# A change to a kernel

A Trainium2 kernel in raw Bass. Each change is traced through the code before it is run; then its result is given, and at the end why.

## The inputs

From the reference program:

~~~python
D_MODEL = 1024
BATCH = 1
SEQ = 256
DEPTH = 1
D_RNN = 1344
RNN_BLOCKS = 16
RNN_BLOCK_W = D_RNN // RNN_BLOCKS
RNN_CONV_W = 4
LRU_C = 8.0
N_HEADS = 16
N_KV = 4
HEAD_DIM = 64
GROUP = N_HEADS // N_KV
CMP_LEN = 32
CMP_STRIDE = 16
CMP_HIDDEN = 128
SEL_LEN = 64
N_SELECT = 16
WINDOW = 512
Q_BLOCK = 64
D_FF = 3 * D_MODEL
FFN_CONV_W = 3
EPS = 1e-6
NEG = -1e30
FORCE = 1e6
DEPTH_2 = 2
N_MIXERS = 4
N_HEADS_2 = D_MODEL // HEAD_DIM
ROPE_THETA = 10000.0
RMS_EPS = 1e-6
NEG_INF = -1e30
ATTN_QBLOCK = 128
MOBA_BLOCK = 256
MOBA_TOPK = 3
MOBA_QCHUNK = 32
MLA_HEADS = N_HEADS_2
MLA_Q_LORA = 3 * D_MODEL // 8
MLA_KV_LORA = D_MODEL // 4
MLA_NOPE = HEAD_DIM
MLA_ROPE = HEAD_DIM // 2
MLA_V = HEAD_DIM
DIL_GROUPS = ((128, 1), (512, 4), (2048, 16))
DIL_HEADS = N_HEADS_2
DIL_BLOCK = 128
SB_HEADS = N_HEADS_2
SB_QBLOCK = 128
D_FF_2 = ((8 * D_MODEL // 3 + 255) // 256) * 256
CONV_WIDTH = 3
_drawn_inputs = setup_inputs
def setup_inputs(seed=0):
    out = dict(first_inputs(seed))
    for name, value in second_inputs(seed + 1).items():
        if name != "x":
            out[name + "_2"] = value
    return out
def setup_inputs(seed=0):
    import zlib
    import numpy as np
    out = dict(_drawn_inputs(seed))
    spreads = {}
    factors = {'norm1_g': 5.21,
     'rg_b_a': 8.0,
     'rg_b_x': 8.0,
     'q_norm_g': 8.0,
     'k_cmp_norm_g': 8.0,
     'k_slc_norm_g': 8.0,
     'k_win_norm_g': 8.0,
     'cmp_pe_k': 8.0,
     'norm2_g': 3.007,
     'ffn_conv_b': 2.933,
     'norm_mix_2': 6.633,
     'norm_ffn_2': 3.029,
     'norm_final_2': 2.842,
     'b_q_norm_2': 8.0,
     'b_kv_norm_2': 8.0,
     'ffn_conv_b_2': 4.299}
    for name, (base, spread) in spreads.items():
        noise = np.random.default_rng([zlib.crc32(name.encode()), seed]).standard_normal(out[name].shape)
        drawn = base * np.exp(spread * noise) if base else spread * noise
        out[name] = jnp.asarray(drawn.astype(out[name].dtype))
    for name, factor in factors.items():
        out[name] = (out[name] * factor).astype(out[name].dtype)
    return out
~~~

## The kernel

This version passes the check below. Parts that the changes do not touch are left out, as marked.

~~~python
from contextlib import ExitStack
import numpy as np
import concourse.bass as bass
from concourse import mybir
F32 = mybir.dt.float32
F32R = mybir.dt.float32r
BF16 = mybir.dt.bfloat16
ALU = mybir.AluOpType
ACT = mybir.ActivationFunctionType
AX = mybir.AxisListType
P = 128
S = 256
TT = S // P
D = 1024
DT = D // P
D_RNN, RNN_BLOCKS = 1344, 16
BW = D_RNN // RNN_BLOCKS
RT = -(-D_RNN // P)
LRU_C = 8.0
NH, NKV, HD = 16, 4, 64
KVW = NKV * HD
CL, CS = 32, 16
NC = (S - CL) // CS + 1
FF0, FF2 = 3072, 2816
QL, KVL, ROPE = 384, 256, 32
EPS = 1e-6
NEG = -1e30
RAW = 3
LATE = 3
RING = 6
WIN = 124
BODY = 6
# ... lines 33 to 47 left out
BASE, N_CHUNKS = {}, 0
for _name, _n in STAGES:
# ... lines 50 to 58 stand in the diff
         ("ln2", 5)]
AT, N_SMALL = {}, 0
# ... lines 61 to 68 stand in the diff
    TILE0[_name] = len(TILE_OWNER)
# ... lines 70 to 80 left out
def build(nc, weight_stream, small_in, x_in, out):
    with ExitStack() as ctx:
        def sb(name, shape, dt=F32):
            return ctx.enter_context(nc.sbuf_tensor(name, shape, dt))
        def sem(name):
            return ctx.enter_context(nc.semaphore(name))
# ... lines 87 to 89 left out
        small = sb("small", [P, N_SMALL])
        x = sb("x", [P, DT, S])
        h_high = sb("h_high", [P, DT, S], F32R)
        h_low = sb("h_low", [P, DT, S], F32R)
# ... lines 94 to 97 left out
        rstd = sb("rstd", [P, S])
        stats = sb("stats", [P, 464])
        arena = sb("arena", [P, 22904])
        bank = [ctx.enter_context(nc.psum_tensor(f"bank{i}", [P, 512], F32)) for i in range(8)]
        acc = bank[4:8]
        def par(name, a=0, n=None):
            at, size = AT[name]
            return small[:, at + a:at + (size if n is None else a + n)]
        def tiles(at, n, w=S):
            return arena[:, at:at + n * w].rearrange("p (k t) -> p k t", t=w)
        ident = par("ident")
        blk2 = par("blk2")
        ones = par("ones", 0, 1)
# ... lines 111 to 114 left out
        gelu_gate = tiles(0, RT)
# ... lines 116 to 122 left out
        rx_scaled = tiles(8448, 2)
# ... lines 124 to 130 left out
        v0 = arena[:, 20224:21248].rearrange("p (b t c) -> p b t c", b=2, t=TT)
# ... lines 132 to 135 left out
        o0 = arena[:, 2048:4096].rearrange("p (t h d) -> p t h d", t=TT, h=NH)
        merge = tiles(4096, 16)
        cmp_p = arena[:, 8192:9216].rearrange("p (t h c) -> p t h c", t=TT, h=NH)
        probs0 = tiles(9216, 3, 384)
        probs_t0 = tiles(10368, 2, 384)
# ... lines 141 to 152 left out
        q2 = tiles(0, NH)
# ... lines 154 to 158 left out
        c_raw = tiles(14336, 6)
# ... lines 160 to 162 left out
        rope_b2 = tiles(19456, 2, 512)
# ... lines 164 to 188 left out
        chunk_loaded = [sem(f"chunk_loaded{i}") for i in range(RAW)]
# ... lines 190 to 195 stand in the diff
        consts_ready = sem("consts_ready")
        zeros_ready = sem("zeros_ready")
        fill_done = sem("fill_done")
        dve_step = sem("dve_step")
# ... lines 200 to 245 left out
        o_read = sem("o_read")
# ... lines 247 to 250 left out
        cmp_copied = sem("cmp_copied")
# ... lines 252 to 257 stand in the diff
        rope_done = sem("rope_done")
# ... lines 259 to 287 left out
        def tile_read(eng, stage, i):
            who, n = TILE_OWNER[TILE0[stage] + i]
            eng.wait_ge(tile_free[who], n)
# ... lines 291 to 348 left out
        def _(pe):
            mm = nc.tensor.matmul
            def split_product(out_ap, c, col, high, low, start, stop):
                wh = w_high[:, c % RING, col:col + P]
                wl = w_low[:, c % RING, col:col + P]
                mm(out_ap, wh, high, start=start, stop=False, skip_group_check=True)
                mm(out_ap, wh, low, start=False, stop=False, skip_group_check=True)
                return mm(out_ap, wl, high, start=False, stop=stop, skip_group_check=True)
# ... lines 357 to 362 left out
            def chunk_here(c, turn=0):
                pe.wait_ge(low_ready, turn + c + 1)
# ... lines 365 to 369 left out
            def column_tiles(stage, high, low, h_wait=None, after=None):
                for i in range(SIZE[stage]):
                    c = BASE[stage] + i
                    chunk_here(c)
                    b = tile_bank(TILE0[stage] + i)
                    for k in range(DT):
                        if i == 0 and h_wait:
                            h_wait(k)
                        last = split_product(b[:, 0:S], c, k * P, high[:, k, :], low[:, k, :],
                                             k == 0, k == DT - 1)
                    last.then_inc(chunk_used, 1)
                    if after:
                        after(i)
# ... lines 383 to 409 left out
            def norm_sums(n):
# ... lines 411 to 415 left out
                if n in (0, 2):
                    for t in range(TT):
                        for k in range(2):
# ... lines 419 to 425 stand in the diff
                    b = bank[h % 3]
# ... lines 427 to 431 left out
                def turn(h):
                    pe.wait_ge(probs_ready, NH * n + h + 1)
                    if h >= 2:
                        pe.wait_ge(probs_copied, NH * n + h - 1)
                    for j in range(3):
                        ins = nc.tensor.transpose(bank[3 + h % 2][:, j * P:(j + 1) * P],
                                                  probs[:, h % 3, j * P:(j + 1) * P], ident)
                    ins.then_inc(probs_turned, 1)
                def values(h):
                    pe.wait_ge(probs_copied, NH * n + h + 1)
                    g = h // 4
                    if h % 4 == 0 and g >= 2:
                        pe.wait_ge(o_read, 4 * n + g - 1)
                    b = bank[5 + g % 2]
                    pt = probs_t[:, h % 2, :]
                    at = (h % 4) * HD
                    mm(b[:, at:at + HD], pt[:, 0:P], v(h, 0), start=True, stop=True)
# ... lines 449 to 461 stand in the diff
# ... lines 462 to 467 left out
            def feed_forward(n, acc_use):
# ... lines 469 to 495 left out
                for j in range(2 + 2 * turns, blocks):
                    c = base + 3 * j - 1
# ... lines 498 to 508 stand in the diff
                c = BASE["w1"] + j // 4
# ... lines 510 to 535 left out
            column_tiles("rx", h_high, h_low, after=compression)
# ... lines 537 to 610 left out
            for t in range(TT):
                for g in range(NKV):
                    ins = mm(bank[3 + 2 * t + g // 2][:, (g % 2) * 256:(g % 2 + 1) * 256],
# ... lines 614 to 625 stand in the diff
            feed_forward(0, ACC_FFN0)
            def turn_rope(e):
# ... lines 628 to 630 left out
                if e >= 2:
                    pe.wait_ge(rope_done, e - 1)
# ... lines 633 to 659 left out
            column_tiles("c2", h_high, h_low,
                         lambda k: pe.wait_ge(h_low_ready, H_N[4] + k // 2 + 1) if k % 2 == 0 else None,
                         after=lambda i: norm_sums(4) if i == 0 else None)
            pe.wait_ge(std_ready, 5)
            pe.wait_ge(c_sq_ready, 1)
            for which, (a, b) in enumerate(((0, 3), (3, 5))):
                for t in range(TT):
                    for e in range(a, b):
# ... lines 668 to 675 stand in the diff
                    ins = mm(acc[1 + which][:, t * P:(t + 1) * P],
# ... lines 677 to 680 left out
                b = tile_bank(TILE0["uq"] + h)
# ... lines 682 to 692 left out
            for m in range(8):
                b = tile_bank(TILE0["uk"] + m)
                for k in range(2):
# ... lines 696 to 699 left out
                    ins = split_product(b[:, 0:S], c, n % 8 * P, h_high[:, 3 + k, :], h_low[:, 3 + k, :],
# ... lines 701 to 713 stand in the diff
                for t in range(TT):
                    for half in range(2):
                        ins = moving_product(acc[2 * t + half][:, :], c, half * 512, 512,
                                             h_high[:, 3 + k, t * P:(t + 1) * P],
                                             h_low[:, 3 + k, t * P:(t + 1) * P], k == 0, k == 1)
# ... lines 719 to 724 stand in the diff
# ... lines 725 to 730 left out
        def _(act):
            fn = nc.scalar.activation
            def split_high(c, i=None):
                if c >= N_CHUNKS:
                    return
                turn, turn_dma = (0, 0) if i is None else (BODY * i, 16 * (BODY // RAW) * i)
                act.wait_ge(chunk_loaded[c % RAW], turn_dma + 16 * (c // RAW + 1))
                if c >= RING:
                    act.wait_ge(chunk_used, turn + c - RING + 1)
                fn(w_high[:, c % RING, :], w_raw[:, c % RAW, :], ACT.Copy).then_inc(high_ready, 1)
            def stage(name, post, count=None):
                for i in range(count or SIZE[name]):
                    c = BASE[name] + i
# ... lines 744 to 749 stand in the diff
# ... lines 750 to 753 left out
            def read_acc(p, ap, scale=1.0):
                fn(ap, acc[p][:, :], ACT.Identity, scale=scale).then_inc(acc_read, 1)
            def norm(n):
                if n == 0:
                    act.wait_ge(x_loaded, 16)
                for p in range(4):
                    if n:
                        act.wait_ge(acc_read, 4 * ACC_OF_NORM[n] + p + 1)
                    if n == 1 and p >= 2:
                        acc_bank_done(act, n, 3)
                    if n < 6:
                        for k in (2 * p, 2 * p + 1):
                            ins = fn(h_high[:, k, :], x[:, k, :], ACT.Identity, scale=par("norm", n * DT + k, 1))
                        ins.then_inc(h_high_ready, 1)
                    fn(pieces(squares, p), pieces(x, p), ACT.Square).then_inc(x_squared, 1)
            def roots(n):
                act.wait_ge(sumsq_ready, n + 1)
                ins = fn(rstd[:, :], acc[0][:, 0:S], ACT.Sqrt, bias=eps_col, scale=1.0 / D)
# ... lines 772 to 779 stand in the diff
                    b = bank[h % 3]
                    fn(probs[:, h % 3, 0:P], b[:, 0:P], ACT.Exp, bias=neg_max[:, h, 0:1],
# ... lines 782 to 787 stand in the diff
                    fn(r_high[:, m, :], bank[m][:, 0:S], ACT.Copy).then_inc(r_high_ready, 1)
            def feed_forward(n):
# ... lines 790 to 817 left out
                with act.Fori(0, turns) as i:
                    for q in range(2):
# ... lines 820 to 838 stand in the diff
                for j in range(2):
                    rows = slice(HD * j, HD * (j + 1))
# ... lines 841 to 847 stand in the diff
                if i == 4:
# ... lines 849 to 855 stand in the diff
                fn(cmp_ht[0:HD, :], acc[2][0:HD, 0:P], ACT.Gelu_apprx_tanh)
                fn(cmp_ht[HD:WIN, :], acc[2][HD:WIN, P:2 * P], ACT.Gelu_apprx_tanh).then_inc(cmp_ht_ready, 1)
# ... lines 858 to 861 left out
            def rx(i):
                tile_read(act, "rx", i)
# ... lines 864 to 867 left out
                if i == 1:
                    act.wait_ge(cmp_ht_turned, 1)
                    fn(cmp_hid[:, 0:60], acc[3][:, 0:60], ACT.Copy)
                    fn(cmp_hid[:, 60:120], acc[3][:, HD:HD + 60], ACT.Copy).then_inc(cmp_hid_ready, 1)
                if i == 4:
                    act.wait_ge(cmp_kv_ready, 1)
                    fn(cmp_kraw, acc[0][:, 0:60], ACT.Identity, scale=par("hg", 1, 1))
                    fn(cmp_ksq, acc[0][:, 0:60], ACT.Square).then_inc(cmp_sq_ready, 1)
                if i == 6:
# ... lines 877 to 883 stand in the diff
                freed(fn(dst[:, m, :], tile("lru", t), ACT.Sigmoid, bias=par(bias, m, 1)))
            lru_posts(act, split_high, lru_gate)
            stage("v", lambda i: None)
            def v_and_gates(i):
# ... lines 888 to 890 left out
                for t in range(TT):
                    fn(stats[:, 200 + 48 * t:248 + 48 * t], acc[2 + t][:, 0:3 * NH],
                       ACT.Sigmoid, scale=rstd_col[:, t:t + 1]).then_inc(acc_read, 1)
            stage("g", v_and_gates)
            def heads(e):
                act.wait_ge(heads_scaled, e + 1)
                fn(head_sq[:, e % 2, :], head_sq[:, e % 2, :], ACT.Square).then_inc(head_sq_ready, 1)
                if e < RT:
# ... lines 899 to 906 stand in the diff
               scale=1.0 / HD).then_inc(head_std_ready, 1)
            fn(head_std[:, :, 4:12, :], head_sumsq[:, :, 4:12, :], ACT.Sqrt, bias=eps64_col).then_inc(head_std_ready, 1)
            act.wait_ge(var_ready, RT)
# ... lines 910 to 917 left out
# ... lines 918 to 930 stand in the diff
            stage("ao", merged)
# ... lines 932 to 956 left out
            def latents(e):
                tile_read(act, "c2", e)
                if e < 5:
# ... lines 960 to 966 stand in the diff
                         bias=eps_col, scale=1.0 / n)
            ins.then_inc(c_std_ready, 1)
            for e in range(5):
                act.wait_ge(c_normed, e + 1)
                fn(h_high[:, e, :], c_norm[:, e, :], ACT.Copy).then_inc(h_high_ready, 1)
# ... lines 972 to 975 left out
                    freed(fn(q2[:, at, :], tile("uq", at), ACT.Copy, scale=(HD + ROPE) ** -0.5))
# ... lines 977 to 982 left out
                        ins = fn(k2[0:HD, 2 * m + j, :], tile("uk", m)[HD * j:HD * (j + 1), :], ACT.Copy)
# ... lines 984 to 1000 left out
        def _(dve):
# ... lines 1002 to 1007 left out
            def link(ins):
                dve.wait_ge(dve_step, mark(ins))
            def split_low(c, i=None):
                if c >= N_CHUNKS:
                    return
# ... lines 1013 to 1025 stand in the diff
            def tile(name, i):
# ... lines 1027 to 1030 left out
            def norm(n):
# ... lines 1032 to 1039 left out
                            ins = v.scalar_tensor_tensor(h_low[:, k, :], x[:, k, :], par("norm", n * DT + k, 1),
                                                         f(h_high[:, k, :]), ALU.mult, ALU.subtract)
# ... lines 1042 to 1046 left out
                v.tensor_tensor(pieces(squares, 0), pieces(squares, 0), pieces(squares, 2),
                                ALU.add).then_inc(squares_ready, 1)
            def inverse_roots(n):
                dve.wait_ge(std_ready, n + 1)
                if n in (0, 2):
                    v.reciprocal(rstd_col, std_col)
                v.reciprocal(rstd[:, :], rstd[:, :]).then_inc(rstd_ready, 1)
                dve.wait_ge(rstd_ready, n + 1)
# ... lines 1055 to 1061 stand in the diff
                    v.tensor_reduce(neg_max[:, h, 0:1], b[:, 0:P], AX.X, ALU.max, negate=True)
                    v.tensor_reduce(neg_max[:, h, 1:2], b[:, P:3 * P], AX.X, ALU.max, negate=True).then_inc(max_ready, 1)
                def copy_turned(h):
                    dve.wait_ge(probs_turned, NH * n + h + 1)
                    if h >= 2:
                        dve.wait_ge(pv_done, NH * n + h - 1)
                    v.tensor_copy(probs_t[:, h % 2, :], bank[3 + h % 2][:, 0:3 * P]).then_inc(probs_copied, 1)
                def output(g):
# ... lines 1070 to 1077 left out
                    if branch is None:
                        v.tensor_tensor(dst, src, wide, ALU.mult).then_inc(o_read, 1)
                    else:
# ... lines 1081 to 1090 stand in the diff
                for m in range(DT):
                    low(r_low[:, m, :], bank[m][:, 0:S], r_high[:, m, :], r_high_ready, R_O[n] + m + 1, r_low_ready)
            def feed_forward(n):
# ... lines 1094 to 1130 left out
                with dve.Fori(0, turns) as i:
                    for q in range(2):
# ... lines 1133 to 1144 stand in the diff
            link(v.reciprocal(s, s2))
# ... lines 1146 to 1151 left out
            link(v.tensor_scalar(s, par("lam"), -1.0, 0.0, ALU.mult, ALU.max))
            link(v.scalar_tensor_tensor(t, t, 2.0, s, ALU.mult, ALU.add))
# ... lines 1154 to 1160 stand in the diff
                dst = windows.rearrange("p (j n) -> p j n", n=WIN)[:, :, HD * which:HD * which + 60]
                dst = dst.rearrange("p j (c g) -> p g j c", g=NKV)
                pos = par(("pek", "pev")[which]).unsqueeze(2).to_broadcast([P, CL // 2, NC])
                for g in range(NKV):
                    pairs = kv2[:, 4 * which + g, :].rearrange("p (n j) -> p j n", j=2)[:, 0, :]
                    for half in range(2):
                        src = pairs[:, 8 * half:8 * half + 8 * NC].rearrange("p (c j) -> p j c", j=8)
                        at = slice(8 * half, 8 * half + 8)
# ... lines 1169 to 1186 stand in the diff
                    ins = v.scalar_tensor_tensor(conv[:, i, back:S], b[:, 0:S - back], par("rcw", (3 - back) * RT + i, 1),
# ... lines 1188 to 1208 left out
                if i == 10:
                    dve.wait_ge(cmp_spread, 1)
                    for j in range(2):
# ... lines 1212 to 1218 stand in the diff
                if gate == 1:
# ... lines 1220 to 1229 left out
            def lru_step(e):
                if e < RT:
                    dve.wait_ge(decay_ready, e + 1)
                    squared.append(mark(v.tensor_tensor(conv[:, e, :], decay[:, e, :], decay[:, e, :], ALU.mult)))
                if e >= 1:
                    variance(e - 1)
            def heads(e):
                if e >= 2:
                    dve.wait_ge(head_sumsq_done, e - 1)
                name, i = ("k", e) if e < 4 else ("q", e - 4)
                scaled(head_sq[:, e % 2, :], name, i)
                tile_read(dve, name, i)
                if e < 4:
                    if e == 0:
                        dve.wait_ge(zeros_ready, 1)
                    branch, g = e // 2, 2 * (e % 2)
                    for j in range(2):
                        rows = slice(HD * j, HD * (j + 1))
                        ins = v.tensor_scalar(k0[rows, branch, j, g + j, :], head_sq[rows, e % 2, :],
                                              par("hg", 2 + branch, 1)[rows, :], None, ALU.mult)
# ... lines 1250 to 1258 stand in the diff
            dve.wait_ge(dve_step, inputs_marked[0])
# ... lines 1260 to 1309 left out
                ins = v.scalar_tensor_tensor(weights_o[:, t, :], cmp_max[:, t, :], par("rowok", t, 1),
                                             nsa_gate[:, t, :, 0], ALU.mult, ALU.mult)
            link(ins)
            for t in range(TT):
                dve.wait_ge(cmp_pv, t + 1)
                for half in range(2):
                    v.tensor_tensor(o0[:, t, 8 * half:8 * half + 8, :],
                                    bank[3 + 2 * t + half][:, :].rearrange("p (h d) -> p h d", h=8),
# ... lines 1318 to 1332 stand in the diff
                if i:
# ... lines 1334 to 1343 left out
            v.tensor_tensor(c64r, par("c64"), rstd[:, :], ALU.mult)
            link(v.tensor_tensor(s64r, par("s64"), rstd[:, :], ALU.mult))
# ... lines 1346 to 1376 left out
            for e in range(6):
                if e < 5:
                    v.scalar_tensor_tensor(c_norm[:, e, :], c_raw[:, e, :], par("ln2", e, 1),
# ... lines 1380 to 1402 stand in the diff
            stage("wo2", lambda i: None, count=DT - LATE)
# ... lines 1404 to 1409 left out
                ins = v.scalar_tensor_tensor(x_norm[:, k, :], x[:, k, :], par("norm", 6 * DT + k, 1), rstd[:, :],
                                             ALU.mult, ALU.mult)
                if k % 2:
                    ins.then_inc(norm_ready, 1)
def column_chunks(w, width=P):
    k, n = w.shape
    padded = np.zeros((k, -(-n // width) * width), w.dtype)
    padded[:, :n] = w
    return padded.reshape(k // P, P, -1, width).transpose(2, 1, 0, 3).reshape(-1, P, k // P * width)
# ... lines 1419 to 1423 left out
def block_chunks(blocks):
    out = np.zeros((-(-len(blocks) // 8), P, 8, P), blocks[0].dtype)
    for n, b in enumerate(blocks):
        out[n // 8, :b.shape[0], n % 8, :b.shape[1]] = b
    return out.reshape(-1, P, D)
# ... lines 1429 to 1434 left out
def lay_out_weights(a):
# ... lines 1436 to 1438 left out
    rx, rg, q, kc, vc, ks, vs, kw, vw, g, mr, ma = (w_in[:, cut[i]:cut[i + 1]] for i in range(12))
# ... lines 1440 to 1447 left out
    c2 = a["b_w_in_2"][0]
    uq = a["b_w_uq_2"][0].reshape(QL, NH, HD + ROPE)
    ukv = a["b_w_ukv_2"][0].reshape(KVL, NH, 2, HD)
# ... lines 1451 to 1456 stand in the diff
                       3).reshape(4, P, D),
# ... lines 1458 to 1463 left out
        "q1": column_chunks(qkv[:, :D]), "k1": column_chunks(qkv[:, D:2 * D]), "v1": row_chunks(qkv[:, 2 * D:]),
# ... lines 1465 to 1472 stand in the diff
# ... lines 1473 to 1475 left out
    return np.concatenate([parts[name] for name, _ in STAGES])
# ... lines 1477 to 1480 left out
def lay_out_small(a):
    out = np.zeros((P, N_SMALL), np.float32)
    def put(name, value):
        at, n = AT[name]
        out[:, at:at + n] = np.asarray(value).reshape(P, n)
# ... lines 1486 to 1492 left out
# ... lines 1493 to 1510 stand in the diff
    put("rcw", np.concatenate([feature_tiles(w) for w in a["rnn_conv_w"]], 1))
# ... lines 1512 to 1542 left out
~~~

## The check

Each version is built for the chip and then run in the instruction-level simulator with its race detector on. The run must end, and the outputs must be finite and agree with the reference within bounds. A version can fail by a data race, a semaphore race, a deadlock, NaN or inf, wrong values, a read of memory that it has not written, or a refusal by the build. The simulator fills memory that was never written with NaN and refuses most reads of bytes that still belong to an earlier tile.

## Change 1, to the kernel above

~~~diff
--- before.py
+++ after.py
@@ -50,9 +50,9 @@
     BASE[_name] = N_CHUNKS
     N_CHUNKS += _n
 SIZE = dict(STAGES)
-SMALL = [("ident", 128), ("mask", 128), ("cmpmask", TT * NC), ("rowok", TT), ("blk2", 2), ("ones", 2),
-         ("eps", 2), ("c64", S), ("s64", S), ("rot64", P), ("c32", S), ("s32", S), ("rot32", P),
-         ("norm", 7 * DT), ("rcw", 4 * RT), ("rcb", RT), ("rba", RT), ("rbx", RT), ("lam", RT),
+SMALL = [("norm", 7 * DT), ("ones", 2), ("eps", 2), ("ident", 128), ("mask", 128), ("cmpmask", TT * NC), ("rowok", TT), ("blk2", 2),
+         ("c64", S), ("s64", S), ("rot64", P), ("c32", S), ("s32", S),
+         ("rcw", 4 * RT), ("rcb", RT), ("rba", RT), ("rbx", RT), ("lam", RT),
          ("hg", 4), ("pek", CL // 2), ("pev", CL // 2), ("w2k", P), ("w2v", HD),
          ("fcw0", 6 * FFN_BLOCKS[0]), ("fcb0", 2 * FFN_BLOCKS[0]), ("fcw1", 3 * FFN_BLOCKS[1]),
          ("fcb1", FFN_BLOCKS[1]), ("fcw2", 3 * FFN_BLOCKS[2]), ("fcb2", FFN_BLOCKS[2]),
@@ -61,8 +61,9 @@
 for _name, _n in SMALL:
     AT[_name] = (N_SMALL, _n)
     N_SMALL += _n
+N_FIRST = AT["ident"][0]
 TILE_STAGES = [("kvc", 4, "dve"), ("rgate", RT, "dve"), ("rx", RT, "dve"), ("lru", 2 * RT, "act"),
-               ("k", 4, "dve"), ("q", 8, "dve"), ("mg", 16, "dve"), ("ao", 8, "dve"),
+               ("k", 4, "dve"), ("q", 8, "dve"), ("ao", 8, "dve"),
                ("q1", 8, "act"), ("k1", 8, "act"), ("c2", 6, "dve"), ("uq", NH, "act"), ("uk", 8, "act")]
 TILE0, TILE_OWNER = {}, []
 for _name, _n, _who in TILE_STAGES:
@@ -190,6 +191,7 @@
         high_ready = sem("high_ready")
         low_ready = sem("low_ready")
         chunk_used = sem("chunk_used")
+        norm_loaded = sem("norm_operands_loaded")
         small_loaded = sem("small_loaded")
         x_loaded = sem("x_loaded")
         out_stored = sem("out_stored")
@@ -252,6 +254,7 @@
         cmp_pv = sem("cmp_pv")
         cmp_done = sem("cmp_done")
         o_turned = sem("o_turned")
+        mg_scaled = sem("merge_gates_scaled")
         merge_gated = sem("merge_gates_ready")
         z_ready = sem("merged_ready")
         rope_turned = sem("rope_turned")
@@ -419,7 +422,7 @@
                             ins = mm(acc[1][:, t:t + 1], squares[:, k, t * P:(t + 1) * P], ones,
                                      start=k == 0, stop=k == 1)
                 ins.then_inc(sumsq_ready, 1)
-            def attention(n, q, kpad, v, probs, probs_t):
+            def attention(n, q, kpad, v, probs, probs_t, between=None):
                 def scores(h):
                     if h >= 3:
                         pe.wait_ge(probs_ready, NH * n + h - 2)
@@ -449,13 +452,15 @@
                     mm(b[:, S + at:S + at + HD], pt[:, P:2 * P], v(h, 0), start=True, stop=False)
                     mm(b[:, S + at:S + at + HD], pt[:, 2 * P:3 * P], v(h, 1), start=False,
                        stop=True).then_inc(pv_done, 1)
-                for h in range(NH + 2):
+                for h in range(NH + 3):
                     if h < NH:
                         scores(h)
-                    if 1 <= h <= NH:
-                        turn(h - 1)
-                    if h >= 2:
-                        values(h - 2)
+                    if 2 <= h < NH + 2:
+                        turn(h - 2)
+                    if h >= 3:
+                        values(h - 3)
+                    if between and h < NH:
+                        between(h)
                 pe.wait_ge(o_read, 4 * n + 4)
             def turn_output(n, o):
                 flat = o.rearrange("p t h d -> p t (h d)")
@@ -498,11 +503,12 @@
                     gate_and_up(j, c)
                     down(j - 1, c + 2)
                 down(blocks - 1, base + 3 * blocks - 1, last=True, sum_next=True)
-            pe.wait_ge(small_loaded, 16)
+            pe.wait_ge(norm_loaded, 16)
             column_tiles("kvc", h_high, h_low,
                          lambda k: pe.wait_ge(h_low_ready, H_N[0] + k // 2 + 1) if k % 2 == 0 else None,
                          after=lambda i: norm_sums(0) if i == 0 else None)
             column_tiles("rgate", h_high, h_low)
+            pe.wait_ge(small_loaded, 16)
             pe.wait_ge(r_low_ready, R_CMP + 1)
             flat_high, flat_low = (r[:, :, :].rearrange("p k t -> p (k t)") for r in (r_high, r_low))
             for j in range(CL // 2):
@@ -614,12 +620,25 @@
                              cmp_pt[:, 4 * t + g, :], cmp_v[:, g, :], start=True, stop=True)
                 ins.then_inc(cmp_pv, 1)
             pe.wait_ge(cmp_done, 4)
+            def merge_gates(h, n):
+                i = 8 * n + h // 2
+                c = BASE["mg"] + i
+                if h % 2 == 0:
+                    chunk_here(c)
+                    if i:
+                        pe.wait_ge(mg_scaled, i)
+                for k in range(4 * (h % 2), 4 * (h % 2) + 4):
+                    ins = split_product(bank[7][:, 0:S], c, k * P, h_high[:, k, :], h_low[:, k, :], k == 0,
+                                        k == DT - 1)
+                if h % 2:
+                    ins.then_inc(chunk_used, 1)
             for n in range(2):
                 attention(n, lambda h, t: q0[:, h // 2, t * P:(t + 1) * P],
                           lambda h: k0[:, n, h % 2, h // 4, :],
-                          lambda h, t: v0[:, n, t, (h // 4) * HD:(h // 4 + 1) * HD], probs0, probs_t0)
+                          lambda h, t: v0[:, n, t, (h // 4) * HD:(h // 4 + 1) * HD], probs0, probs_t0,
+                          lambda h: merge_gates(h, n))
+            pe.wait_ge(mg_scaled, 16)
             turn_output(0, o0)
-            column_tiles("mg", h_high, h_low)
             column_tiles("ao", r_high, r_low)
             pe.wait_ge(acc_read, 4 * ACC_YR + 4)
             output_projection("wo", h_high, h_low, lambda k: pe.wait_ge(h_low_ready, H_Z + k + 1))
@@ -668,8 +687,6 @@
                         ins = mm(acc[0][:, 2 * which + t:2 * which + t + 1], c_sq[:, e, t * P:(t + 1) * P], ones,
                                  start=e == a, stop=e == b - 1)
             ins.then_inc(c_sumsq, 1)
-            tile_read(pe, "c2", 5)
-            mm(acc[3][:, 0:S], par("rot32"), c_raw[:, 5, :], start=True, stop=True).then_inc(rope_turned, 1)
             pe.wait_ge(c_rstd_ready, 1)
             for which in range(2):
                 for t in range(TT):
@@ -701,13 +718,6 @@
                                         k == 0, k == 1)
                     if n % 8 == 7:
                         ins.then_inc(chunk_used, 1)
-            for e in range(8):
-                tile_read(pe, "uq", 2 * e + 1)
-                if e >= 2:
-                    pe.wait_ge(rope_done, 17 + e - 1)
-                mm(acc[e % 2][:, :], par("rot32"), q2[:, 2 * e:2 * e + 2, :].rearrange("p h t -> p (h t)"),
-                   start=True, stop=True).then_inc(rope_turned, 1)
-            pe.wait_ge(rope_done, 16 + 1 + 8)
             for k in range(2):
                 c = BASE["uv"] + k
                 chunk_here(c)
@@ -719,6 +729,7 @@
                 ins.then_inc(chunk_used, 1)
             tile_read(pe, "uk", 7)
             pe.wait_ge(k2_ready, 1)
+            pe.wait_ge(rope_done, 16 + 1 + 8)
             pe.wait_ge(zeros_ready, 3)
             pe.wait_ge(acc_read, 4 * ACC_V2 + 4)
             attention(3, lambda h, t: q2[:, h, t * P:(t + 1) * P], lambda h: k2[:, h, :],
@@ -744,6 +755,11 @@
                     act.wait_ge(chunk_used, c + 1)
                     post(i)
                     split_high(c + RING)
+            def stage_behind(name, post):
+                for i in range(SIZE[name]):
+                    c = BASE[name] + i
+                    split_high(c + RING)
+                    post(i)
             def late_splits(end, count):
                 for c in range(end - count, end):
                     split_high(c + RING)
@@ -772,8 +788,12 @@
                 if n in (0, 2):
                     ins = fn(std_col, acc[1][:, 0:TT], ACT.Sqrt, bias=eps_col, scale=1.0 / D)
                 ins.then_inc(std_ready, 1)
-            def attention(n, probs):
-                for h in range(NH):
+            def attention(n, probs, between=None):
+                for h in range(NH + 1):
+                    if h == NH:
+                        if between:
+                            between(h)
+                        break
                     act.wait_ge(max_ready, NH * n + h + 1)
                     if h >= 3:
                         act.wait_ge(probs_turned, NH * n + h - 2)
@@ -782,6 +802,8 @@
                        accum_out=sums[:, 0, h:h + 1])
                     fn(probs[:, h % 3, P:3 * P], b[:, P:3 * P], ACT.Exp, bias=neg_max[:, h, 1:2],
                        accum_out=sums[:, 1, h:h + 1]).then_inc(probs_ready, 1)
+                    if between:
+                        between(h)
             def output_high(n):
                 for m in range(DT):
                     act.wait_ge(o_turned, DT * n + m + 1)
@@ -820,19 +842,23 @@
                         step(1 + q, base + 2 + 3 * q, i)
                 for j in range(1 + 2 * turns, blocks):
                     step(j, base + 3 * j - 1)
+            act.dma_start(small[:, 0:N_FIRST], small_in[:, 0:N_FIRST]).then_inc(norm_loaded, 16)
             act.dma_start(x[:, :, :], x_in).then_inc(x_loaded, 16)
-            act.dma_start(small[:, :], small_in).then_inc(small_loaded, 16)
+            act.dma_start(small[:, N_FIRST:], small_in[:, N_FIRST:]).then_inc(small_loaded, 16)
+            act.wait_ge(norm_loaded, 16)
+            split_high(0)
+            norm(0)
+            for c in range(1, RING // 2):
+                split_high(c)
             act.wait_ge(small_loaded, 16)
             fn(ident_b[:, :], ident, ACT.Copy)
             fn(mask_b[:, :], par("mask"), ACT.Copy).then_inc(consts_ready, 1)
             fn(lru_t[0], par("lam"), ACT.Abs).then_inc(act_step, 1)
             act.wait_ge(act_step, 1)
             fn(lru_t[1], lru_t[0], ACT.Exp, scale=-1.0).then_inc(act_step, 1)
-            split_high(0)
-            norm(0)
-            for c in range(1, RING):
+            roots(0)
+            for c in range(RING // 2, RING):
                 split_high(c)
-            roots(0)
             def kvc(i):
                 tile_read(act, "kvc", i)
                 g = 4 * (i // 2) + 2 * (i % 2)
@@ -841,7 +867,7 @@
                     fn(kv2[0:HD, g + j, :], kv_scaled[rows, i, :], ACT.Copy)
                     ins = fn(kv2[HD:P, g + j, 0:S - 1], kv_scaled[rows, i, 1:S], ACT.Copy)
                 ins.then_inc(kv2_ready, 1)
-            stage("kvc", kvc)
+            stage_behind("kvc", kvc)
             def rgate(i):
                 tile_read(act, "rgate", i)
                 fn(gelu_gate[:, i, :], gelu_gate[:, i, :], ACT.Gelu_apprx_tanh)
@@ -849,7 +875,7 @@
                     act.wait_ge(windows_ready, 2)
                     fn(r_high[:, :, :].rearrange("p k t -> p (k t)")[:, 0:CL // 2 * WIN], windows,
                        ACT.Copy).then_inc(r_high_ready, 1)
-            stage("rgate", rgate)
+            stage_behind("rgate", rgate)
             def hidden_cmp(i):
                 if i < 3:
                     return
@@ -877,7 +903,7 @@
                     act.wait_ge(cmp_sumsq_ready, 1)
                     fn(cmp_std[0:60, :], acc[2][0:60, 0:1], ACT.Sqrt, bias=eps_col[0:60, :],
                        scale=1.0 / HD).then_inc(cmp_std_ready, 1)
-            stage("rx", rx)
+            stage_behind("rx", rx)
             conv_high(RT - 1)
             def lru_gate(t, gate, m):
                 dst, bias = ((r_gate, "rba"), (i_gate, "rbx"))[gate]
@@ -899,8 +925,8 @@
                     fn(decay[:, e, :], r_gate[:, e, :], ACT.Exp, scale=lru_k[:, e:e + 1])
                     fn(r_gate[:, e, :], r_gate[:, e, :], ACT.Tanh, scale=lru_kn[:, e:e + 1]).then_inc(decay_ready, 1)
             tile_read(act, "lru", 2 * RT - 1)
-            stage("k", heads)
-            stage("q", lambda i: heads(4 + i))
+            stage_behind("k", heads)
+            stage_behind("q", lambda i: heads(4 + i))
             act.wait_ge(head_sumsq_done, 12)
             head_sumsq = acc[0][:, 0:48].rearrange("p (t e j) -> p t e j", t=TT, j=2)
             fn(head_std[:, :, 0:4, :], head_sumsq[:, :, 0:4, :], ACT.Sqrt, bias=eps_col,
@@ -918,13 +944,15 @@
             fn(cmp_p[:, :, :, 0:NC], cmp_s, ACT.Exp).then_inc(cmp_probs, 1)
             act.wait_ge(cmp_turned, 1)
             fn(cmp_pt[:, 0:4, :], bank[1][:, :], ACT.Copy).then_inc(cmp_copied, 1)
-            attention(0, probs0)
-            attention(1, probs0)
+            def merge_gate(h, n):
+                if h and h % 2 == 0:
+                    split_high(BASE["mg"] + 8 * n + h // 2 - 1 + RING)
+            for n in range(2):
+                attention(n, probs0, lambda h: merge_gate(h, n))
             output_high(0)
-            def merge_gate(i):
-                tile_read(act, "mg", i)
-                fn(merge[:, i, :], merge[:, i, :], ACT.Sigmoid).then_inc(merge_gated, 1)
-            stage("mg", merge_gate)
+            act.wait_ge(mg_scaled, 16)
+            for i in range(4):
+                fn(merge[:, 4 * i:4 * i + 4, :], merge[:, 4 * i:4 * i + 4, :], ACT.Sigmoid).then_inc(merge_gated, 1)
             def merged(i):
                 act.wait_ge(z_ready, i + 1)
                 fn(h_high[:, i, :], y_rnn[:, i, :], ACT.Copy).then_inc(h_high_ready, 1)
@@ -960,7 +988,7 @@
                     ins = fn(c_sq[:, e, :], c_raw[:, e, :], ACT.Square)
                     if e == 4:
                         ins.then_inc(c_sq_ready, 1)
-            stage("c2", latents)
+            stage_behind("c2", latents)
             act.wait_ge(c_sumsq, 1)
             for which, n in enumerate((QL, KVL)):
                 ins = fn(c_std[:, 2 * which:2 * which + 2], acc[0][:, 2 * which:2 * which + 2], ACT.Sqrt,
@@ -1013,13 +1041,15 @@
                 dve.wait_ge(high_ready, (0 if i is None else BODY * i) + c + 1)
                 v.tensor_tensor(w_low[:, c % RING, :], w_raw[:, c % RAW, :], f(w_high[:, c % RING, :]),
                                 ALU.subtract).then_inc(low_ready, 1)
-            def stage(name, post, wait=True, count=None):
+            def stage(name, post, wait=True, count=None, then=None):
                 for i in range(count or SIZE[name]):
                     c = BASE[name] + i
                     if wait:
                         dve.wait_ge(chunk_used, c + 1)
                     post(i)
                     split_low(c + RING)
+                    if then:
+                        then(i)
             def late_splits(end, count):
                 for c in range(end - count, end):
                     split_low(c + RING)
@@ -1055,7 +1085,7 @@
             def scaled(dst, name, i):
                 dve.wait_ge(chunk_used, BASE[name] + i + 1)
                 v.tensor_tensor(dst, tile(name, i), rstd[:, :], ALU.mult).then_inc(tile_free["dve"], 1)
-            def attention(n, o, probs_t, branch=None):
+            def attention(n, o, probs_t, branch=None, before=None, after=None):
                 def row_max(h):
                     dve.wait_ge(scores_ready, NH * n + h + 1)
                     b = bank[h % 3]
@@ -1081,10 +1111,14 @@
                         link(v.tensor_tensor(o_part, src, wide, ALU.mult))
                         v.tensor_tensor(dst, dst, o_part, ALU.add).then_inc(o_read, 1)
                 for h in range(NH + 3):
+                    if before and h <= NH:
+                        before(h)
                     if h < NH:
                         row_max(h)
-                    if 1 <= h <= NH:
-                        copy_turned(h - 1)
+                    if 2 <= h < NH + 2:
+                        copy_turned(h - 2)
+                    if after and h <= NH:
+                        after(h)
                     if h >= 3 and h % 4 == 2:
                         output((h - 3) // 4)
             def output_low(n):
@@ -1133,12 +1167,16 @@
                         step(1 + q, base + 2 + 3 * q, i)
                 for j in range(1 + 2 * turns, blocks):
                     step(j, base + 3 * j - 1)
-            dve.wait_ge(small_loaded, 16)
+            dve.wait_ge(norm_loaded, 16)
             dve.wait_ge(x_loaded, 16)
             split_low(0)
             norm(0)
-            for c in range(1, RING):
+            for c in range(1, RING // 2):
                 split_low(c)
+            inverse_roots(0)
+            for c in range(RING // 2, RING):
+                split_low(c)
+            dve.wait_ge(small_loaded, 16)
             z, s, s2, t = lru_t[1], lru_t[0], lru_t[2], lru_t[3]
             dve.wait_ge(act_step, 2)
             link(v.tensor_scalar(s2, z, 2.0, None, ALU.add))
@@ -1154,7 +1192,6 @@
             v.tensor_scalar(lru_kn, t, LRU_C, None, ALU.mult)
             v.tensor_scalar(lru_k, t, -LRU_C, None, ALU.mult)
             v.memset(windows.rearrange("p (j n) -> p j n", n=WIN)[:, :, 60:HD], 0.0)
-            inverse_roots(0)
             stage("kvc", lambda i: scaled(kv_scaled[:, i, :], "kvc", i))
             def window(which):
                 dve.wait_ge(kv2_ready, 2 * which + 2)
@@ -1169,18 +1206,16 @@
                         ins = v.tensor_tensor(dst[:, g, at, :], src, pos[:, at, :], ALU.add)
                 ins.then_inc(windows_ready, 1)
             def rgate(i):
-                scaled(gelu_gate[:, i, :], "rgate", i)
                 if i in (1, 2):
                     window(i - 1)
                 if i == 6:
                     flat = [r[:, :, :].rearrange("p k t -> p (k t)")[:, 0:CL // 2 * WIN] for r in (r_low, r_high)]
                     low(flat[0], windows, flat[1], r_high_ready, 1, r_low_ready)
-            stage("rgate", rgate)
+            stage("rgate", lambda i: scaled(gelu_gate[:, i, :], "rgate", i), then=rgate)
             stage("w1", lambda i: None)
             def conv_low(i):
                 low(r_low[:, i, :], conv[:, i, :], r_high[:, i, :], r_high_ready, R_CONV + i + 1, r_low_ready)
             def rx(i):
-                scaled(rx_scaled[:, i % 2, :], "rx", i)
                 dve.wait_ge(tap_ready, i + 1)
                 b = rx_scaled[:, i % 2, :]
                 for back in (1, 2, 3):
@@ -1212,7 +1247,7 @@
                         rows = slice(HD * j, HD * (j + 1))
                         ins = v.tensor_tensor(cmp_k[rows, j, :], cmp_kraw[rows, :], acc[3][rows, 0:60], ALU.mult)
                     ins.then_inc(head_normed, 1)
-            stage("rx", rx)
+            stage("rx", lambda i: scaled(rx_scaled[:, i % 2, :], "rx", i), then=rx)
             conv_low(RT - 1)
             inputs_marked = [0]
             def lru_input(t, gate, m):
@@ -1250,9 +1285,8 @@
                 else:
                     ins = v.tensor_scalar(q0[:, e - 4, :], head_sq[:, e % 2, :], par("hg", 0, 1), None, ALU.mult)
                 ins.then_inc(heads_scaled, 1)
-                lru_step(e)
-            stage("k", heads)
-            stage("q", lambda i: heads(4 + i))
+            stage("k", heads, then=lru_step)
+            stage("q", lambda i: heads(4 + i), then=lambda i: lru_step(4 + i))
             dve.wait_ge(head_std_ready, 2)
             v.reciprocal(stats[:, 148:196], stats[:, 100:148]).then_inc(head_rstd_ready, 1)
             dve.wait_ge(scale_ready, 1)
@@ -1318,15 +1352,24 @@
                                     weights_o[:, t, 8 * half:8 * half + 8].unsqueeze(2).to_broadcast([P, 8, HD]),
                                     ALU.mult).then_inc(cmp_done, 1)
             dve.wait_ge(cmp_done, 4)
-            attention(0, o0, probs_t0, branch=1)
-            dve.wait_ge(o_read, 4)
-            attention(1, o0, probs_t0, branch=2)
+            def merge_gate(h, n):
+                i = 8 * n + h // 2 - 1
+                if h and h % 2 == 0:
+                    dve.wait_ge(chunk_used, BASE["mg"] + i + 1)
+                    v.tensor_tensor(merge[:, i, :], bank[7][:, 0:S], rstd[:, :], ALU.mult).then_inc(mg_scaled, 1)
+            def merge_split(h, n):
+                if h and h % 2 == 0:
+                    split_low(BASE["mg"] + 8 * n + h // 2 - 1 + RING)
+            for n in range(2):
+                if n:
+                    dve.wait_ge(o_read, 4)
+                attention(n, o0, probs_t0, branch=1 + n, before=lambda h: merge_gate(h, n),
+                          after=lambda h: merge_split(h, n))
             output_low(0)
-            stage("mg", lambda i: scaled(merge[:, i, :], "mg", i))
             def merge_low(i):
                 low(h_low[:, i, :], y_rnn[:, i, :], h_high[:, i, :], h_high_ready, H_Z + i + 1, h_low_ready)
             def merged(i):
-                dve.wait_ge(merge_gated, 8 + i + 1)
+                dve.wait_ge(merge_gated, 3 + i // 4)
                 v.tensor_tensor(merge[:, 8 + i, :], merge[:, 8 + i, :], tile("ao", i), ALU.mult).then_inc(tile_free["dve"], 1)
                 link(v.tensor_tensor(merge[:, i, :], merge[:, i, :], y_rnn[:, i, :], ALU.mult))
                 v.tensor_tensor(y_rnn[:, i, :], merge[:, i, :], merge[:, 8 + i, :], ALU.add).then_inc(z_ready, 1)
@@ -1380,23 +1423,28 @@
                                            acc[1 if e < 3 else 2][:, 0:S], ALU.mult, ALU.mult).then_inc(c_normed, 1)
                 if e:
                     low(h_low[:, e - 1, :], c_norm[:, e - 1, :], h_high[:, e - 1, :], h_high_ready, H_C + e, h_low_ready)
-            rows = slice(HD, HD + ROPE)
-            dve.wait_ge(rope_turned, 17)
+            rows, other = slice(HD, HD + ROPE), slice(HD + ROPE, P)
+            tile_read(dve, "c2", 5)
             v.tensor_tensor(rope_a2[rows, 0, 0:S], c_raw[rows, 5, :], par("c32")[rows, :], ALU.mult)
-            link(v.tensor_tensor(rope_b2[rows, 0, 0:S], acc[3][rows, 0:S], par("s32")[rows, :], ALU.mult))
+            link(v.tensor_tensor(rope_b2[rows, 0, 0:S], c_raw[other, 5, :], par("s32")[other, :], ALU.mult))
             v.tensor_tensor(c_raw[rows, 5, :], rope_a2[rows, 0, 0:S], rope_b2[rows, 0, 0:S], ALU.add).then_inc(rope_done, 1)
-            stage("uq", lambda i: None)
-            stage("uk", lambda i: None)
-            for e in range(8):
+            def query_rope(e):
                 a = rope_a2[rows, e % 2, :].rearrange("p (h t) -> p h t", h=2)
                 b = rope_b2[rows, e % 2, :].rearrange("p (h t) -> p h t", h=2)
-                q = q2[rows, 2 * e:2 * e + 2, :]
                 tile_read(dve, "uq", 2 * e + 1)
-                v.tensor_tensor(a, q, par("c32")[rows, :].unsqueeze(1).to_broadcast([ROPE, 2, S]), ALU.mult)
-                dve.wait_ge(rope_turned, 17 + e + 1)
-                link(v.tensor_tensor(b, acc[e % 2][rows, :].rearrange("p (h t) -> p h t", h=2),
-                                     par("s32")[rows, :].unsqueeze(1).to_broadcast([ROPE, 2, S]), ALU.mult))
-                v.tensor_tensor(q, a, b, ALU.add).then_inc(rope_done, 1)
+                v.tensor_tensor(a, q2[rows, 2 * e:2 * e + 2, :],
+                                par("c32")[rows, :].unsqueeze(1).to_broadcast([ROPE, 2, S]), ALU.mult)
+                link(v.tensor_tensor(b, q2[other, 2 * e:2 * e + 2, :],
+                                     par("s32")[other, :].unsqueeze(1).to_broadcast([ROPE, 2, S]), ALU.mult))
+                v.tensor_tensor(q2[rows, 2 * e:2 * e + 2, :], a, b, ALU.add).then_inc(rope_done, 1)
+            roped = 0
+            for i in range(SIZE["uq"]):
+                dve.wait_ge(chunk_used, BASE["uq"] + i + 1)
+                split_low(BASE["uq"] + i + RING)
+                while (3 * (2 * roped + 1) + 2) // 8 <= i and roped < 8:
+                    query_rope(roped)
+                    roped += 1
+            stage("uk", lambda i: None)
             stage("uv", lambda i: None)
             attention(3, o2, probs_t2)
             output_low(2)
@@ -1451,6 +1499,7 @@
     uk = ukv[:, :, 0, :].reshape(KVL, D)
     uv = ukv[:, :, 1, :].reshape(KVL, D)
     d0 = FF0
+    swap = np.roll(np.arange(ROPE), ROPE // 2)
     parts = {
         "kvc": column_chunks(np.concatenate([kc, vc], 1)), "rgate": column_chunks(rg),
         "w1": np.stack([a[n].reshape(4, 4, P, P).transpose(0, 2, 1, 3) for n in ("cmp_w1_k", "cmp_w1_v")],
@@ -1465,8 +1514,9 @@
         "wo1": row_chunks(a["a_w_o_2"][0]),
         "ffn1": ffn_chunks(a["ffn_w_gate_2"][0], a["ffn_w_up_2"][0], a["ffn_w_down_2"][0]),
         "c2": np.concatenate([column_chunks(c2[:, :QL + KVL]),
-                              column_chunks(c2[:, QL + KVL - HD:QL + KVL + ROPE])]),
-        "uq": block_chunks([uq[k * P:(k + 1) * P, h] for h in range(NH) for k in range(3)]),
+                              column_chunks(np.concatenate([c2[:, QL + KVL - HD:], c2[:, QL + KVL:][:, swap]], 1))]),
+        "uq": block_chunks([np.concatenate([uq[k * P:(k + 1) * P, h], uq[k * P:(k + 1) * P, h, HD:][:, swap]], 1)
+                            for h in range(NH) for k in range(3)]),
         "uk": block_chunks([uk[k * P:(k + 1) * P, m * P:(m + 1) * P] for m in range(8) for k in range(2)]),
         "uv": row_chunks(uv), "wo2": row_chunks(a["b_w_o_2"][0]),
         "ffn2": ffn_chunks(a["ffn_w_gate_2"][1], a["ffn_w_up_2"][1], a["ffn_w_down_2"][1]),
@@ -1493,18 +1543,21 @@
     put("blk2", row[:, None] // HD == np.arange(2))
     put("ones", np.ones((P, 2)))
     put("eps", np.tile([EPS, HD * EPS], (P, 1)))
-    for name, dim, first in (("64", HD, 0), ("32", ROPE, HD)):
+    for name, dim in (("64", HD), ("32", ROPE)):
         inv = (np.float32(10000.0) ** (-np.arange(0, dim, 2, dtype=np.float32) / np.float32(dim))).astype(np.float32)
         angle = (token.astype(np.float32)[None, :] * inv[:, None]).astype(np.float32)
         table = np.tile(angle, (P // (dim // 2), 1))
         put("c" + name, np.cos(table))
         put("s" + name, np.sin(table))
-        rot = np.zeros((P, P))
-        for at in range(first, P if first == 0 else first + dim, dim):
-            for j in range(dim // 2):
-                rot[at + dim // 2 + j, at + j] = -1.0
-                rot[at + j, at + dim // 2 + j] = 1.0
-        put("rot" + name, rot)
+    half = ROPE // 2
+    sines = out[:, AT["s32"][0]:AT["s32"][0] + S]
+    sines[HD + ROPE:HD + ROPE + half] *= -1.0
+    rot = np.zeros((P, P))
+    for at in range(0, P, HD):
+        for j in range(HD // 2):
+            rot[at + HD // 2 + j, at + j] = -1.0
+            rot[at + j, at + HD // 2 + j] = 1.0
+    put("rot64", rot)
     norms = [a["norm1_g"], a["norm2_g"], a["norm_mix_2"][0], a["norm_ffn_2"][0], a["norm_mix_2"][1],
              a["norm_ffn_2"][1], a["norm_final_2"]]
     put("norm", np.concatenate([feature_tiles(g) for g in norms], 1))
~~~

### Trace

1. Hunks in order.
 - SMALL: norm, ones and eps move to the front, `rot32` goes, `N_FIRST = AT["ident"][0]` is added, and "mg" leaves TILE_STAGES.
 - New semaphores `norm_loaded` and `mg_scaled`.
 - PE attention: turn lags by 2, values by 3, and a `between` hook is added. The first `small_loaded` wait becomes `norm_loaded`. `merge_gates` uses bank[7]. The rot32 matmuls go, and the `rope_done` wait moves.
 - ACT: `stage_behind`, a `between` hook, two small DMAs, start-up reordered, merge sigmoids in four blocks of four tiles.
 - DVE: `then` hook, `before`/`after` in attention, start-up reordered, rope read from partitions 96 to 127.
 - Host: c2 and uq gain swapped rope columns, s32 is signed, rot32 is removed.

2. Small layout. norm 56 + ones 2 + eps 2 gives N_FIRST = 60. `small[:, 0:60]` and `small[:, 60:]` are disjoint and cover the tensor. `AT` is by name, so `put` follows. Does an early reader need a later column? ACT `norm(0)` reads `par("norm", ...)`, DVE `norm(0)` the same, and `roots(0)` uses eps_col; all lie in the first 60. PE `norm_sums(0)` uses ones and squares. `ident` on PE is used after `pe.wait_ge(small_loaded, 16)`, before w1. The kvc and rgate products use only weights and h. DVE waits `small_loaded` before `par("lam")`. Closed.

3. Start-up deadlock. ACT does split 0, norm(0), splits 1 and 2, then small_loaded, Abs, Exp, roots(0), splits 3 to 5. DVE does split_low(0), norm(0), lows 1 and 2, `inverse_roots(0)`, lows 3 to 5. `roots(0)` waits for `sumsq_ready`, which PE raises by `norm_sums(0)` after kvc tile 0. That needs chunk 0 and h_low, both already given. `inverse_roots(0)` waits for `std_ready` 1, given by ACT. DVE lru waits `act_step` 2, given before roots. No cycle. Chunk loads, RAW 3: chunk 3 reuses raw slot 0, whose release is `low_ready` for chunk 0 under the unseen loader. Lows 0 to 2 precede the wait. Closed.

4. `stage_behind`: ACT calls `split_high(c + RING)`, which waits `chunk_used` of c + 1, before `post(i)`. DVE in `stage` does `post(i)` and then `split_low(c + RING)`, which needs `high_ready` c + 7. For rgate: DVE `then(6)` waits `r_high_ready` 1, while ACT rgate waits `windows_ready` 2, from `then` 2. DVE's low for tile 6 precedes `then(6)`. ACT post(i) needs tile_read i, from DVE post(i), before its low. No cycle there. For rx, ACT at i=1 waits `cmp_ht_turned`; PE `compression` is partly unseen. DVE `then(10)` waits `cmp_spread`. DVE splitting earlier than before only moves chunk availability ahead of the tap wait, which helps PE. In heads, DVE at e waits `head_sumsq_done` e-1; ACT heads(e) follows split e. lru_step(e) waits `decay_ready` e+1, which ACT heads(e) gives after `head_sq_ready`. Closed.

5. rx_scaled has two slots. DVE `scaled(rx_scaled[:, i % 2, :])` at i+2 comes after `then(i)` has waited `tap_ready` i+1, so the ACT tap read of slot i%2 has finished. DVE's own reads in then(i) precede the write in queue order. The order post, split, then within i keeps this.

6. PE attention turn. scores(h) waits `probs_ready` h-2 before rewriting bank[h % 3]. probs has 3 slots: ACT h waits `probs_turned` h-2, that is, turn(h-3) finished. PE iteration h=3: scores(3), turn(1), values(0). ACT h=3 needs turn(0), issued at iteration 2. turn(0) at iteration 2 needs probs_ready 1. DVE at h=2: row_max(2), copy_turned(0). scores(3) needs probs_ready 1. Fine. probs_t slots: copy_turned(h) waits `pv_done` h-1, that is values(h-2). At DVE iteration 4, copy_turned(2) needs values(0), at PE iteration 3. turn(h) writes bank[3 + h % 2] and waits probs_copied h-1. At PE iteration 4, turn(2) needs copy(0), at DVE iteration 2. values(h) at PE iteration h+3 needs copy h+1, at DVE iteration h+2. DVE's last loop index is NH+2 = 18; `copy_turned(15)` runs at 17 and output(3) at h=18. output(0) runs at h=6, and values(8), at PE 11, waits o_read 1. Good.

7. bank[7] against attention: scores use 0 to 2, turns 3 and 4, values 5 and 6 (`bank[5 + g % 2]`). Bank 7 is free. Earlier use: cmp pv uses bank[3 + 2t + g//2], up to bank 6; other acc[3] uses close before in head and cmp steps. `cmp_done` 4 comes from DVE. The earlier acc[3] reader for `head_normed` stands in the diff, and any broadcast in bank 7 for head rstd lies in left-out lines, but those normed heads feed the cmp scores whose completion precedes `cmp_done`. Closed on the data chain.

8. merge_gates values: h even waits chunk_here and `mg_scaled` i; h=0,n=0 gives i=0. k 0 to 3 at even h, 4 to 7 at odd, `start` at k==0, `chunk_used` at odd. Is the accumulation mixed with other banks' groups? Bank 7 only, so no bit clearing. DVE before(h) at h=2: waits `chunk_used` for i=0, given at PE iteration 1 after between(1). PE iteration 1 needs nothing of DVE row_max(2). PE between(2) waits mg_scaled 1, given by DVE before(2), ahead of row_max(2). DVE iteration 1 row_max(1) needs scores(1). Fine. ACT between(2) does split_high for mg0+6, waits chunk_used, and then DVE after(2) waits high_ready. ACT reaches it after probs 2, needing row_max(2), which DVE issues before. copy_turned(0) at DVE 2 needs turn(0) at PE 2. PE turn(0) needs probs_ready 1. Closed.

9. The end of each n: i=7 at h=16. DVE before(16) in n=0 waits chunk_used from PE h=15. In n=1, between(0) i=8 needs mg_scaled 8, given. DVE after(16) needs high from ACT between(16), which is the `h == NH` branch. DVE then goes to copy(15) at 17; PE turn(15) at 17. ACT between(16) waits chunk_loaded and chunk_used. mg chunks 0 to 5 were split by the yr stage's `c + RING`; STAGES is untouched, so the chunk order q, yr, mg, ao stands as before.

10. h_high and h_low: previously read by column_tiles("mg") after attention, so still the first norm's. The merge buffer is `tiles(4096, 16)`, arena 4096 to 8191. Formerly it was written after attention; now during it. o0 covers 2048 to 4095, cmp_p 8192 onward, probs0 9216 to 10367, probs_t0 after. q0, k0, cmp_s and o_part placements are left out. gelu_gate at 0 to 2815 is already dead under o0. Could an attention-time tensor lie in 4096 to 8191? The cmp scratch is finished by cmp_done. Unseen placements decide the rest; the name and neighbouring allocations show merge sitting between o0 and cmp_p, no overlap printed.

11. Merge sigmoids: four ops, `merge_gated` 1 to 4. merged(i) needs tiles i and 8+i: tile 8+i is in block 2 + i//4, count 3 + i//4. i=0 gives 3, i=7 gives 4. ACT waits mg_scaled 16 first. Mixed table sets do not affect the result. PE waits mg_scaled 16 before `turn_output`, whose banks 0 to 7 include bank 7. column_tiles("ao") uses tile_bank, whose numbering shifts with 16 tiles removed; owners are counted from TILE_OWNER, so it is consistent. If banks alternate, 16 keeps parity.

12. Rope. c2 tile 5: `c2[:, 640-64+...]`: column QL+KVL-HD onward is 64+32 = 96 wide, plus 32 swapped gives 128. rows = 64:96, other = 96:128. The DVE product reads c_raw[other] and s32[other], writes rope_b2[rows]. Two inputs start at quadrant 3, the output at quadrant 2: inputs agree, and a shifted output is used in passing copies such as k2[0:HD] from tile rows HD*j. Correct. angle tables tile with period 16, so 96+j equals j. `np.tile(angle, (P // 16, 1))` gives 128 rows. `sines` is a view of out. c64/s64 untouched.

13. uq blocks: 64+32+32 = 128 columns, and q2 receives all 128 partitions of the tile with a scale. Scores contract over q2 and k2 with 128 partitions: q2 rows 96 to 127 are now nonzero, so k2 rows 96 to 127 must be zero. `zeros_ready` 3 is waited by PE, and `kpad` with k2[0:HD] and rope rows 64:96 leaves 96:128 for the zero fill; formerly q2 there was zero as well. k2's rope copy is from c_raw[rows], in left-out lines; the wait on zeros just before attention 3 supports the zero fill.

14. `rope_turned` counts: turn_rope uses 16 earlier; counts 17 onward go. `rope_done` 16+1+8 is waited by PE before attention. query_rope order: 3 blocks per head, head 2e+1 ends at block 6e+5, chunk (6e+5)//8: e=0 →0, e=7 → 47//8 = 5; SIZE uq 6, so all eight run. The ACT copy of uq needs only PE, and DVE tile_read waits on ACT. ACT uq splits of later chunks: ACT's order there is partly left out; DVE's low for i+6 precedes rope, and needs ACT's high, which follows chunk_used. uq tiles freed by act do not need DVE. rope_a2 slot reuse is within DVE: the add e-2 reads before the later write in program order. The linked write b waits; a was issued earlier.

15. The riskiest new access is bank[7] between PE and DVE, closed by `pe.wait_ge(mg_scaled, i)` and the DVE `chunk_used` wait; next is q2's nonzero rows 96 to 127, closed by the k2 zero fill only through unseen lines. No printed fault was met, so a pass is the forecast.

Verdict before the run: it passes the check (chance of passing: 75 in 100).

### Result

The version failed with a data race.

~~~text
RaceCondition: Single-core race (core 0)
WRITE(arena) without proper synchronization with prior op READ(arena) which is DVE instruction #1269, but this WRITE is only synchronized with DVE instructions through #1268.
Prior Instruction I-10350 : DVE TensorTensor wait:S[dve_step]>=139 out=[dt.float32@arena_set+1481472:[[22904, 32], [1, 256]]] in=[dt.float32@arena_set+1484288:[[22904, 32], [1, 256]], dt.float32@arena_set+1485312:[[22904, 32], [1, 256]]] op=AluOpType.add  update:S[rope_done]++1
Current Instruction I-10355 : DVE TensorTensor wait:S[tile_read_act]>=40 out=[dt.float32@arena_set+1484288:[[22904, 32], [1, 512]]] in=[dt.float32@arena_set+1465856:[[22904, 32], [1, 512]], dt.float32@small_set+141214:[[2191, 32], [0, 2], [1, 256]]] op=AluOpType.mult 
~~~

## Trying a fix

The message names two DVE instructions. I-10350 is the key rope add into `c_raw[rows, 5, :]`, reading slot 0 of `rope_a2` and `rope_b2`. I-10355 is the first product of `query_rope(0)`, rewriting slot 0 of `rope_a2` with only the `tile_read_act` wait. The preceding `link` covers DVE through #1268, the sine product; the add is #1269, and program order does not cover it. The new uq loop, which calls `query_rope` right there, set this off. The repair needs a wait on the add: `rope_done` 17, since 16 increments precede it and `16 + 1 + 8` is the final count. One wait before the loop protects both buffers. For e >= 2 the `link` in `query_rope(e - 1)` already covers the add of e - 2, and e = 1 uses the other slot.

~~~diff
--- before.py
+++ after.py
@@ -1438,4 +1438,5 @@
                                      par("s32")[other, :].unsqueeze(1).to_broadcast([ROPE, 2, S]), ALU.mult))
                 v.tensor_tensor(q2[rows, 2 * e:2 * e + 2, :], a, b, ALU.add).then_inc(rope_done, 1)
+            dve.wait_ge(rope_done, 17)
             roped = 0
             for i in range(SIZE["uq"]):
~~~

The add itself raises `rope_done` to 17, so the wait proves that its reads of both slot 0 buffers have ended. It waits only for earlier DVE work, so it can add no cycle, and the later eight increments stay behind it. What remains is what the race hid: left-out users of slot 1 during uq, the zero rows 96 to 127 of `k2`, and the values of merge and rope. Those look sound in the printed lines. Chance of passing: 85 in 100.

The patched version passed the check.

The run confirms that one wait on `rope_done` closes the race, and that no second fault stood behind it in the simulator; the patched version was not run on a chip. The patch cures the fault and keeps the early query rope. It gives up only starting the first uq `split_low` before the add completes. That 16 increments come earlier, and that the zero rows of `k2` "look sound in the printed lines", rested on left-out lines.

## Why change 1 failed

The message supplies the rule: DVE program order alone does not order a write after an earlier read. Before the change, the first `chunk_used` wait of `stage("uk")` needed a `low_ready` raised after the add, and so covered it. For a chip, the Trainium skill measures same-engine read-after-write as unsafe; strict FIFO and the intervening `split_low` make harm from this write-after-read unlikely.

The trace in hindsight. Step 14 went wrong: "rope_a2 slot reuse is within DVE: the add e-2 reads before the later write in program order." It took queue order for an ordering, and it looked only at reuse between query trips, so the c2 rope's use of slot 0 just before e=0 was not checked. For e of 2 or more its result holds, but through the `link` of the trip before. The printed `link` helper, and `dve.wait_ge(rstd_ready, n + 1)` after DVE's own reciprocal, show that DVE work is ordered by semaphores here.

"The linked write b waits" is also inexact: `link` waits after `b` is issued and so protects the add, not the write of `b`.

Step 15 then ranked `bank[7]` as the riskiest access and met no printed fault, although the add and the unordered write of `a` both stand in the diff.

Step 5 leans on queue order in the same way for `rx_scaled`; the run of the patched version raised no objection there, but the reason given is not sufficient.

To carry over. When work on one engine is moved ahead of a stage, check each reused scratch slot against its last reader before the first trip, and find a semaphore wait that covers that reader. A `link` on the instruction before the reader does not cover it.
